# A change to a kernel

A Trainium2 kernel in raw Bass for eight cores. Each change is traced through the code before it is run; then its result is given, and at the end why.

## The inputs

From the reference program:

~~~python
D_MODEL = 1024
BATCH = 1
SEQ = 1024
DEPTH = 1
GRID_W = 64
CTX_LEN = 256
N_MLA_HEADS = 8
MLA_Q_RANK = 256
MLA_KV_RANK = 128
MLA_NOPE_DIM = 64
MLA_ROPE_DIM = 32
MLA_QK_DIM = MLA_NOPE_DIM + MLA_ROPE_DIM
MLA_V_DIM = 64
N_GLA_HEADS = 4
GLA_DK = 64
GLA_DV = 128
GLA_GATE_RANK = 16
GLA_GATE_NORM = 16.0
GLA_CHUNK = 64
D_FF = 2816
MACARON_WEIGHT = 0.5
Q_BLOCK = 128
ROPE_BASE = 10000.0
EPS = 1e-6
N_MOD = 9
D_MLA_OUT = N_MLA_HEADS * MLA_V_DIM
D_GLA_OUT = N_GLA_HEADS * GLA_DV
D_MIX = D_MLA_OUT + D_GLA_OUT
IN_SPLITS = (MLA_Q_RANK, MLA_KV_RANK + MLA_ROPE_DIM, N_GLA_HEADS * GLA_DK, N_GLA_HEADS * GLA_DK,
             D_GLA_OUT, D_GLA_OUT, 2 * GLA_GATE_RANK)
D_IN = 256 + 160 + 256 + 256 + 512 + 512 + 32
kernel_name = "hybrid_mla_gla_macaron_dit_block"
_drawn_inputs = setup_inputs
def setup_inputs(seed: int = 0) -> dict:
    key = jax.random.key(seed)
    ks = jax.random.split(key, 24)
    f32 = jnp.float32
    nrm = lambda k, shape, s: jax.random.normal(k, shape, f32) * s
    L, D = DEPTH, D_MODEL
    return {
        "x": nrm(ks[0], (BATCH, SEQ, D), 1.0),
        "c": nrm(ks[1], (BATCH, D), 1.0),
        "ctx": nrm(ks[2], (BATCH, CTX_LEN, D), 1.0),
        "c_ctx": nrm(ks[3], (D,), 1.0),
        "w_ada": nrm(ks[4], (L, D, N_MOD * D), 0.5 * D ** -0.5),
        "b_ada": nrm(ks[5], (L, N_MOD * D), 0.02),
        "norm_pre": 1.0 + nrm(ks[6], (L, 3, D), 0.05),
        "norm_post": 1.0 + nrm(ks[7], (L, 3, D), 0.05),
        "ffn1_w_in": nrm(ks[8], (L, D, 2 * D_FF), D ** -0.5),
        "ffn1_w_out": nrm(ks[9], (L, D_FF, D), D_FF ** -0.5),
        "ffn2_w_in": nrm(ks[10], (L, D, 2 * D_FF), D ** -0.5),
        "ffn2_w_out": nrm(ks[11], (L, D_FF, D), D_FF ** -0.5),
        "w_in": nrm(ks[12], (L, D, D_IN), D ** -0.5),
        "mla_q_norm": 1.0 + nrm(ks[13], (L, MLA_Q_RANK), 0.05),
        "mla_w_qb": nrm(ks[14], (L, MLA_Q_RANK, N_MLA_HEADS * MLA_QK_DIM), MLA_Q_RANK ** -0.5),
        "mla_kv_norm": 1.0 + nrm(ks[15], (L, MLA_KV_RANK), 0.05),
        "mla_w_kvb": nrm(ks[16], (L, MLA_KV_RANK, N_MLA_HEADS * (MLA_NOPE_DIM + MLA_V_DIM)), MLA_KV_RANK ** -0.5),
        "gla_w_a_fwd": nrm(ks[17], (L, GLA_GATE_RANK, N_GLA_HEADS * GLA_DK), GLA_GATE_RANK ** -0.5),
        "gla_b_a_fwd": nrm(ks[18], (L, N_GLA_HEADS * GLA_DK), 0.1),
        "gla_w_a_bwd": nrm(ks[19], (L, GLA_GATE_RANK, N_GLA_HEADS * GLA_DK), GLA_GATE_RANK ** -0.5),
        "gla_b_a_bwd": nrm(ks[20], (L, N_GLA_HEADS * GLA_DK), 0.1),
        "gla_norm": 1.0 + nrm(ks[21], (L, GLA_DV), 0.05),
        "w_out": nrm(ks[22], (L, D_MIX, D), D_MIX ** -0.5),
    }
def setup_inputs(seed=0):
    import zlib
    import numpy as np
    out = dict(_drawn_inputs(seed))
    spreads = {}
    factors = {'norm_post': 2.913,
     'mla_q_norm': 8.0,
     'mla_kv_norm': 8.0,
     'gla_b_a_fwd': 6.474,
     'gla_b_a_bwd': 6.363,
     'gla_norm': 20.797}
    for name, (base, spread) in spreads.items():
        noise = np.random.default_rng([zlib.crc32(name.encode()), seed]).standard_normal(out[name].shape)
        drawn = base * np.exp(spread * noise) if base else spread * noise
        out[name] = __import__('jax').numpy.asarray(drawn.astype(out[name].dtype))
    for name, factor in factors.items():
        out[name] = (out[name] * factor).astype(out[name].dtype)
    return out
~~~

## The kernel

This version passes the check below. Parts that the changes do not touch are left out, as marked.

~~~python
from contextlib import ExitStack
import numpy as np
import concourse.bass as bass
from concourse import mybir
CORES = 8
P = 128
D = 1024
DK = D // P
LAT = 1024
CTX = 256
TOK = LAT + CTX
FF = 2816
# ... lines 13 to 16 left out
GH, GDK, GDV, GRANK = 4, 64, 128, 16
GATES = GH * GDK
# ... lines 19 to 21 left out
BANK = 512
# ... lines 23 to 42 left out
def build(nc, x_t, cond, cond_cols, w_shift, w_ada, b_ada, pre, post, f1_in, f1_out, f2_in, f2_out, w_ks, w_tm, w_ow,
          rope_wa, consts_d, mask_d, gnorm_d, w_qb, w_kvb, w_out, out):
    with ExitStack() as ctx:
# ... lines 46 to 141 left out
        kv_own = put("kv_own", [P, 3 * GATES], F32, at=kb(8))
        tm_hi = put("tm_hi", [P, DK, 3 * GATES], F32R, at=kb(11))
        gnorm_row = put("gnorm_row", [P, GDV], F32, at=kb(39))
        gla_zero = put("gla_zero", [P, GATES], F32, at=kb(35))
        gla_tot = put("gla_tot", [P, GATES], F32)
        gla_tf1 = put("gla_tf1", [P, GATES], F32)
        gla_carry = put("gla_carry", [P, GATES], F32)
        la = put("la", [P, 4, 2 * GATES], F32, at=kb(40))
        later = put("later", [P, 4, 2 * GATES], F32)
        kd = put("kd", [P, 4, GH, 2, GDK], F32)
        decayed = put("decayed", [P, 2, 2 * GATES], F32)
        zt = put("zt", [P, 2, 2 * GATES], F32)
        assert plan["at"] == kb(72)
        tm_raw = put("tm_raw", [P, DK, 3 * GATES], F32, at=kb(120))
        tm_lo = put("tm_lo", [P, DK, 3 * GATES], F32R, at=kb(120))
# ... lines 157 to 168 left out
        kv_ring = put("kv_ring", [P, 4, 3 * GATES], F32, at=kb(177))
        zo = put("zo", [P, 4, P], F32, at=kb(153))
# ... lines 171 to 177 left out
        gk = put("gk", [P, 2, P], F32)
# ... lines 179 to 314 left out
        def ada_unit(dve, n):
# ... lines 316 to 321 left out
            if n == len(UNITS) - 1:
                dve.wait_ge(ada_mul, ADA_A + n + 1)
                ada_gains(dve, 2, 5, slice(0, 2), (1,), (0,))
                dve.wait_ge(gains_done, 3)
                ada_gains(dve, 5, 9, slice(0, 1), (2,), (1, 2))
# ... lines 327 to 337 left out
        def ada_a_finish(dve):
            dve.wait_ge(ada_mul, ADA_A)
            dve.wait_ge(consts_in, CONSTS)
            ada_gains(dve, 1, 2, slice(0, 2), (0,), ())
# ... lines 342 to 385 left out
        def norm_square(act, q, n, k):
# ... lines 387 to 396 left out
            elif n == SUMMED and k < 2:
# ... lines 398 to 610 left out
        def product(pe, n, i):
# ... lines 612 to 618 left out
            elif i == 0:
# ... lines 620 to 626 left out
        def context_product(pe, n, tile):
# ... lines 628 to 631 left out
            elif tile:
                pe.wait_ge(s_lo_s, entry(n + 1, 0))
            elif n % 2:
# ... lines 635 to 687 left out
        def u_store(sp, n, b):
# ... lines 689 to 695 left out
            elif b == 1:
                sp.wait_ge(ut_s, turned + 1)
                row(3, u4_f[:, :], 1)
            elif b == 2:
# ... lines 700 to 705 left out
            elif b == 3:
# ... lines 707 to 999 left out
        def y_load(sp, s):
# ... lines 1001 to 1003 left out
            elif s == 1:
                sp.wait_ge(s_lo_s, entry(H, 0))
            elif s == 3:
                sp.wait_ge(p_mm, steps_before(H - 1) + STEP_OF[4] + 1)
            elif s == 5:
                sp.wait_ge(p_mm, steps_before(H - 1) + STEP_OF[5] + 1)
            elif s == 6:
                sp.wait_ge(p_mm, steps_before(H))
            elif s == 7:
                sp.wait_ge(u_s, adds_before(H))
                rows_out(sp, 1, H // 2)
            elif s == 8:
                for b in range(5):
                    rows_out(sp, b, H // 2)
            elif s >= YL + YC_RING:
                y_read(sp, s - YC_RING)
            elif s >= YL:
                y_read(sp, (69, 73, 73, 73, 74, 76)[s - YL])
            elif s >= Y_RING:
# ... lines 1023 to 1066 left out
        def y_claim(pe, q, m):
# ... lines 1068 to 1072 left out
            elif q == 1:
# ... lines 1074 to 1077 left out
            elif q == 2:
# ... lines 1079 to 1083 left out
        def y_latent(pe, s):
# ... lines 1085 to 1088 left out
            for m in range(4):
                if p == 0:
                    y_claim(pe, q, m)
                x = slice(m * P, (m + 1) * P)
# ... lines 1093 to 1098 left out
        def y_context(pe, s):
# ... lines 1100 to 1103 left out
            for m in range(DK):
# ... lines 1105 to 1108 left out
                x = slice(m * P, (m + 1) * P)
# ... lines 1110 to 1122 left out
        def y_add(dve, q, part=range(4)):
            def plus(out, a, b):
                dve.tensor_tensor(out, a, bank[:, b], ALU.add).then_inc(u_s, 1)
            for m in part:
# ... lines 1127 to 1131 left out
                elif q == 2:
                    dve.wait_ge(u_s, U_ADDS + m + 1)
                    plus(low, low, m)
                elif q == 3:
                    dve.wait_ge(u_s, U_ADDS + 4 + m + 1)
                    plus(high, low, 4 + m)
                elif q == 4:
                    dve.wait_ge(u_s, U_ADDS + 8 + m + 1)
                    plus(res[0][:, 4 + m], high, m)
                elif q == 5:
# ... lines 1142 to 1155 left out
        def many(kind, *n):
            return [(kind, i) for i in n]
        TM_LOADS = DK // 2
        TM_ORDER = (1, 2, 3, 4, 5, 6, 7, 0)
        def mixed():
# ... lines 1161 to 1190 left out
            at(C + 7, *many("h", 0, 1))
            at(C + 14, *many("hc", 0, 1))
            at(C + 16, *many("owl", 0, 1))
            at(C + 20, *many("ow", 0, 1))
            order = []
            for s in range(NY):
# ... lines 1197 to 1201 left out
                for x in range(Y_RING, NY):
                    if s == (x - Y_RING if x < YL else (71, 73, 73, 73, 74, 76)[x - YL] if x < YL + YC_RING else
                             x - YC_RING):
                        order.append(("ld", x))
                if YL + 4 <= s + 4 < NY:
                    order.append(("ldu", s + 4))
            parts = [("kq", (c, m, k)) for c in (0, 1) for m in range(2) for k in range(DK)]
            def some(n):
                nonlocal order, parts
                order, parts = order + parts[:n], parts[n:]
            order += [("x", (2, k)) for k in range(DK)] + many("owl", 2, 3) + many("tml", *range(TM_LOADS))
            order += [("sq", (3, 6)), ("ps", (3, 5)), ("sq", (3, 7)), ("ps", (3, 6)), ("ev", 4), ("ev", 5),
                      ("ps", (3, 7)), ("root", 3), ("ev", 6), ("ev", 7), ("own", 0), ("own", 1), *many("owl", 4, 5)]
            for k in range(DK + 2):
                order.append(("sc", (3, k)))
                if k < DK:
                    order.append(("sq", (4, k)))
                if 1 <= k <= DK:
                    order.append(("ps", (4, k - 1)))
                some(1)
            order.append(("root", 4))
            for k in range(DK):
                order.append(("sc", (4, k)))
                if k:
                    order.append(("sq", (5, k - 1)))
                if k >= 2:
                    order.append(("ps", (5, k - 2)))
                some(1)
            order += [("ow", 2), ("sq", (5, DK - 1)), ("ps", (5, DK - 2)), ("ow", 3), ("ps", (5, DK - 1)), ("root", 5),
                      ("ow", 4), ("ow", 5), ("kvc", 0), ("sidec", 0)]
            for r in range(2, 6):
                order += [("own", r), ("owl", r + 4)]
            for k in range(DK + 6):
                if 2 <= k < DK + 4:
                    order.append(("owh", 4 + k))
                if k < DK + 2:
                    order.append(("sc", (5, k)))
                if 3 <= k < DK + 5:
                    order.append(("owd", 3 + k))
                if 2 <= k < DK + 2:
                    order += [("kq", (2, m, k - 2)) for m in range(2)]
                if k >= 4:
                    order.append(("own", 2 + k))
                    if 6 + k < 2 * DK:
                        order.append(("owl", 6 + k))
                if 6 <= k < DK + 5:
                    order.append(("ts", k - 6))
                some(1)
            assert not parts
            order += [("ts", DK - 1), ("kvc", 2), ("sidec", 2), ("oac", 0), ("ogc", 0), ("kvc", 1), ("sidec", 1)]
            return order
        RAW, OW_SLOTS = 4, 4
        MIX = mixed()
        ROWS_AT = {2: (0,), 4: (1,), 6: (2,), 7: (3,)}
# ... lines 1256 to 1268 stand in the diff
            [("t", HEADS - 1), ("pv", HEADS - 2), ("wo", 0), ("wo", 1), ("pv", HEADS - 1), ("g1", 0), ("mT", 0),
             ("wo", 2), ("wo", 3), ("g1", 1)])
        SIDE_ORDER = (1, 3, 2)
        turns, had = {}, [0] * 8
        def turn(name, b):
            turns[name] = b, had[b]
            had[b] += 1
        six = 0
        for kind, i in MIX + STEPS:
            if kind == "y":
                if i == YL:
                    for b in range(4, 8):
                        turn(("yc", b), b)
            elif kind == "own":
                if i % DK == 0:
                    turn(("oa" if i < DK else "og", 0), 6 if i < DK else 7)
            elif kind == "kq":
                c, m, k = i
                if k == 0:
# ... lines 1288 to 1296 stand in the diff
            elif kind in ("z", "E", "S", "T", "kvs", "V", "qT", "pv", "o"):
                turn((kind, i), 6 + six % 2)
                six += 1
            elif kind == "row":
                turn((kind, i, 0), 6)
                turn((kind, i, 1), 7)
        wide, wide_turns = 0, {}
        for kind, i in STEPS:
            if kind in ("q", "K", "s", "t", "mT"):
                wide_turns[kind, i] = (wide % 2, wide // 2)
                wide += 1
        bank_full = [sem(f"bank_full{b}") for b in range(8)]
        bank_free = [sem(f"bank_free{b}") for b in range(8)]
        wide_full = [sem(f"wide_full{b}") for b in range(2)]
        wide_free = [sem(f"wide_free{b}") for b in range(2)]
        def claim(pe, name):
            b, n = turns[name]
            if n:
                pe.wait_ge(bank_free[b], n)
            return bank[:, b]
        def full(eng, name):
            b, n = turns[name]
            eng.wait_ge(bank_full[b], n + 1)
            return bank[:, b]
        def freed(eng, name):
            b, n = turns[name]
            eng.wait_ge(bank_free[b], n + 1)
        def b_full(name):
            return bank_full[turns[name][0]]
        def b_free(name):
            return bank_free[turns[name][0]]
        def kq_bank(name, c):
            t0 = CTX if name == "side" and c == 2 else 0
            return bank[:, turns[name, c][0], t0:t0 + CHUNKS[c][1]]
        def wide_claim(pe, name):
            g, n = wide_turns[name]
            if n:
                pe.wait_ge(wide_free[g], n)
            else:
                for b in range(3 * g, 3 * g + 3):
                    pe.wait_ge(bank_free[b], had[b])
            return bank[:, 3 * g:3 * g + 3]
# ... lines 1339 to 1351 left out
        wq_in, wkv_in, mask_in, rope_in, gnorm_in = (sem(f"{n}_in") for n in ("wq", "wkv", "mask", "rope", "gnorm"))
# ... lines 1353 to 1374 left out
        HALVES = (slice(0, DK // 2), slice(DK // 2, DK))
# ... lines 1376 to 1378 left out
        wa = rope[0:2 * GRANK + 1, 0:2 * GATES]
# ... lines 1380 to 1400 left out
        def later_f(c, i):
            if i == len(SLOTS[c]) - 1:
                return gla_tot[:, :] if c == 2 else gla_zero[:, :]
            return later[:, i, 0:GATES]
        def later_b(c, i):
            if i == 0:
                return (gla_zero[:, :], later[:, 0, GATES:], gla_carry[:, :])[c]
            return later[:, i, GATES:]
# ... lines 1409 to 1426 left out
        def second_sync(sp):
# ... lines 1428 to 1438 left out
            for kind, i in MIX:
                if kind == "ld":
# ... lines 1441 to 1461 left out
            full(sp, ("gk", 7))
# ... lines 1463 to 1474 left out
            wide_done(sp, ("K", HEADS // 2 - 1))
# ... lines 1476 to 1494 left out
        def second_tensor(pe):
# ... lines 1496 to 1501 left out
                last.then_inc(b_full(("h", i)), 1)
            def kq(c, m, k):
                name, w = ("kv", "side")[m], CHUNKS[c][1]
                if k == 0 and not (m and c == 2):
                    claim(pe, (name, c))
                acc = kq_bank(name, c)
                if c == 0 and m == 0 and k == 0:
                    pe.wait_ge(ks_lo_s, KS_LOADS)
                if c == 2:
                    pe.wait_ge(n2.lo, 2 * DK + k + 1)
                elif k == 0:
                    pe.wait_ge(n2.lo, DK * (c + 1))
                x = slice(m * P, (m + 1) * P)
                last = split3(pe, acc, (ks_hi[:, k, x], ks_lo[:, k, x]), (a_hi[c][:, k], a_lo[c][:, k]),
                              k == 0 and (c < 2 or m == 0), k == DK - 1 and (c < 2 or m == 1))
                if k == DK - 1:
                    last.then_inc(b_full((name, c)), 1)
            def own_col(r):
                name, k = ("oa" if r < DK else "og", 0), r % DK
                acc = claim(pe, name) if k == 0 else bank[:, turns[name][0]]
                pe.wait_ge(ow_lo_s, r + 1)
                last = split3(pe, acc, (a_hi[0][:, k, 0:P], a_lo[0][:, k, 0:P]),
                              split_of(KS_LOADS + r)[0:2], k == 0, k == DK - 1)
                last.then_inc(ow_mm if k < DK - 1 else b_full(name), 1)
            def gT(_):
                acc = claim(pe, ("gT", 0))
                pe.wait_ge(own_out, 1)
                for p in range(2):
                    last = pe.transpose(acc[:, p * P:(p + 1) * P], gq_tok[:, p * P:(p + 1) * P], ident)
                last.then_inc(b_full(("gT", 0)), 1)
            def kT(_):
                acc = claim(pe, ("kT", 0))
                freed(pe, ("gk", 0))
                for p in range(2):
                    last = pe.transpose(acc[:, p * P:(p + 1) * P], kv_own[:, p * P:(p + 1) * P], ident)
                last.then_inc(b_full(("kT", 0)), 1)
            def zo_(_):
                acc = claim(pe, ("zo", 0))
                pe.wait_ge(rope_in, 16)
                pe.wait_ge(own_ones, 1)
                pe.wait_ge(ga_out, 1)
                for i in range(4):
# ... lines 1544 to 1553 stand in the diff
                            pe.wait_ge(tm_lo_s, i + 1)
                        last = split3(pe, acc, (a_hi[c][:, k, x], a_lo[c][:, k, x]),
                                      (tm_hi[:, k, cols], tm_lo[:, k, cols]), i == 0, i == DK - 1)
                    last.then_inc(b_full((name, t)), 1)
            def lv(l):
                if l < LEVELS:
                    pe.wait_ge(lv_mul, l + 1)
                else:
                    pe.wait_ge(diag_mul, 1)
                for hh in range(2):
                    acc = claim(pe, ("lv", l, hh))
                    r = slice(64 * hh, 64 * hh + 64)
                    for p in range(2):
                        k_of = gk[r, p] if l == LEVELS else k_lev[r, l % 2, p]
                        last = pe.matmul(acc[:, p * P:(p + 1) * P], k_of, q_lev[r, l % 2, p], start=True, stop=True)
                    last.then_inc(b_full(("lv", l, hh)), 1)
            def z(t):
                acc = claim(pe, ("z", t))
                pe.wait_ge(ga_out, SIDE_ORDER[chunk_of(t)])
                pe.matmul(acc, side[0:2 * GRANK + 1, t * P:(t + 1) * P], wa, start=True, stop=True)\
                    .then_inc(b_full(("z", t)), 1)
            def E(t):
                c, i = index(t)
                acc = claim(pe, ("E", t))
                freed(pe, ("z", SLOTS[c][-1]))
                freed(pe, ("z", SLOTS[c][-2]))
                pe.wait_ge(gla_r, c + 1)
                for d, rest in ((0, later_f(c, i)), (1, later_b(c, i))):
                    x = slice(d * GATES, (d + 1) * GATES)
                    pe.matmul(acc[:, x], tri[:, d], la[:, i, x], start=True, stop=False)
                    last = pe.matmul(acc[:, x], ones[:, :], rest, start=False, stop=True)
                last.then_inc(b_full(("E", t)), 1)
            def T(_):
                acc = claim(pe, ("T", 0))
                pe.wait_ge(gla_r, 2)
                for h in range(GH):
                    last = pe.matmul(acc[0:GDK, h:h + 1], gla_tf1[:, h * GDK:(h + 1) * GDK], ones[:, 0:1], start=True,
                                     stop=True)
                last.then_inc(b_full(("T", 0)), 1)
            def S(c):
                acc = claim(pe, ("S", c))
                pe.wait_ge(kd_out, 2 * SLOTS[c][-1])
                for t in SLOTS[c]:
                    freed(pe, ("gv", t))
                for h in range(GH):
                    for i, t in enumerate(SLOTS[c]):
                        x = slice(GATES + h * GDV, GATES + (h + 1) * GDV)
                        last = pe.matmul(acc[:, h * GDV:(h + 1) * GDV], flat(kd[:, i, h]), kv_tok(t)[:, x],
                                         start=(i == 0), stop=(i == len(SLOTS[c]) - 1))
                last.then_inc(b_full(("S", c)), 1)
            def o(_):
                acc = claim(pe, ("o", 0))
                for hh in range(2):
                    freed(pe, ("lv", LEVELS, hh))
                pe.wait_ge(qd_mul, 4)
                freed(pe, ("S", 2))
                freed(pe, ("gv", 0))
                for h in range(GH):
                    x = acc[:, h * GDV:(h + 1) * GDV]
                    pe.matmul(x, attn[:, h % 2, h // 2], kv_own[:, GATES + h * GDV:GATES + (h + 1) * GDV], start=True,
# ... lines 1614 to 1616 left out
            def kvs(c):
                t0, w, _ = CHUNKS[c]
                acc = claim(pe, ("kvs", c))
                pe.wait_ge(kv_squared, 1)
                pe.matmul(acc[:, 0:w], ones[:, :], kv_sq[:, t0:t0 + w], start=True, stop=True)\
                    .then_inc(b_full(("kvs", c)), 1)
            def qT(_):
                acc = claim(pe, ("qT", 0))
# ... lines 1625 to 1627 left out
                last.then_inc(b_full(("qT", 0)), 1)
            def q(_):
# ... lines 1630 to 1632 left out
                for h in range(HEADS):
                    x = slice(h * P, (h + 1) * P)
# ... lines 1635 to 1638 left out
            def V(t):
                acc = claim(pe, ("V", t))
                pe.wait_ge(wkv_lo_s, 1)
                pe.wait_ge(kvn_lo_s, 1)
                x = slice(t * P, (t + 1) * P)
                split3(pe, acc, (kvn_hi[:, x], kvn_lo[:, x]), (wkv_hi[:, BANK:], wkv_lo[:, BANK:]), True, True)\
                    .then_inc(b_full(("V", t)), 1)
            def K(pr):
                acc = wide_claim(pe, ("K", pr))
                pe.wait_ge(wkv_lo_s, 1)
                pe.wait_ge(kvn_lo_s, 1)
                x = slice(pr * P, (pr + 1) * P)
# ... lines 1651 to 1653 left out
                last.then_inc(w_full(("K", pr)), 1)
            def s(h):
# ... lines 1656 to 1658 left out
                if h % 2:
                    wide_freed(pe, ("K", h // 2))
# ... lines 1661 to 1663 left out
                    last = split3(pe, acc[:, c, 0:w], (q_hi[0:QK, h], q_lo[0:QK, h]),
                                  (k_hi[0:QK, h % 2, t0:t0 + w], k_lo[0:QK, h % 2, t0:t0 + w]), True, True)
                last.then_inc(w_full(("s", h)), 1)
            def t_(h):
                acc = flat(wide_claim(pe, ("t", h)))
                wide_freed(pe, ("s", h))
                for t in range(TILES):
                    x = slice(t * P, (t + 1) * P)
                    last = pe.transpose(acc[:, x], probs[:, h % 2, x], ident)
                last.then_inc(w_full(("t", h)), 1)
            def pv(h):
                acc = claim(pe, ("pv", h))
                wide_freed(pe, ("t", h))
                freed(pe, ("V", TILES - 1))
                freed(pe, ("V", TILES - 2))
                x = slice(h * VD, (h + 1) * VD)
                for t in range(TILES):
                    k = slice(t * P, (t + 1) * P)
                    both = acc[:, 0:2 * VD].rearrange("p (a v) -> p a v", v=VD)
                    pe.matmul(both, p_hi[h % 2][:, k], v_parts[:, :, t, x], start=t == 0, stop=False)
                    last = pe.matmul(acc[:, 0:VD], p_lo[h % 2][:, k], v_hi[:, t, x], start=False, stop=t == TILES - 1)
                last.then_inc(b_full(("pv", h)), 1)
            def row(i):
                pe.wait_ge(gains_done, 4)
                col = (gain_post[:, 1], gain_pre[:, 2], mods[:, 6], gain_post[:, 2])[i]
                for half in range(2):
                    acc = claim(pe, ("row", i, half))
                    for k in range(4):
                        last = pe.matmul(acc[:, k * P:(k + 1) * P],
                                         col[:, 4 * half + k, 0:1].to_broadcast([P, P]), ident, start=True, stop=True)
                    last.then_inc(b_full(("row", i, half)), 1)
            def turned(acc, src):
                for k in range(DK):
                    last = pe.transpose(acc[:, k * P:(k + 1) * P], src[:, k * P:(k + 1) * P], ident)
                return last
            def mT(_):
                acc = flat(wide_claim(pe, ("mT", 0)))
                for name in (("pv", HEADS - 1), ("pv", HEADS - 2), ("o", 0)):
                    freed(pe, name)
                turned(acc, mix).then_inc(w_full(("mT", 0)), 1)
            def skip(_):
# ... lines 1705 to 1711 stand in the diff
            assert wide % 2 == 0
            pe.wait_ge(wide_free[0], wide // 2)
            y = flat(bank[:, 0:2])
            for k in range(DK):
                pe.wait_ge(wo_lo_s, k + 1)
                pe.wait_ge(m_lo_s, 1)
                for c in range(2):
                    x = slice(c * BANK, (c + 1) * BANK)
                    last = split3(pe, y[:, x], (m_hi[:, k], m_lo[:, k]), (wo_hi[k % WO][:, x], wo_lo[k % WO][:, x]),
                                  k == 0, k == DK - 1)
                last.then_inc(wo_mm, 1)
            for x in range(2):
                pe.wait_ge(own_sum, x + 2)
                for k in range(4):
                    last = pe.transpose(bank[:, 3 + x, k * P:(k + 1) * P], tmp[:, x * BANK + k * P:x * BANK + (k + 1) * P],
                                        ident)
                last.then_inc(aT_mm, 1)
            def hidden2(g):
                acc = bank[:, g % 2]
                if g >= 2:
                    pe.wait_ge(u2_s, g - 1)
                for k in range(DK):
                    if k % 4 == 0:
                        if g == 0:
                            pe.wait_ge(m_lo_s, 2 + k // 4)
                        pe.wait_ge(g1_lo_s, 2 * g + 1 + k // 4)
                    last = split3(pe, acc, (m_hi[:, k], m_lo[:, k]), (g1_hi[g % 2][:, k], g1_lo[g % G_SLOTS][:, k]),
                                  k == 0, k == DK - 1)
                last.then_inc(h2_mm, 1)
            def turn2(g):
                pe.wait_ge(u2_s, g + 1)
                acc = bank[:, 2 + g % 2]
                if g >= 2:
                    pe.wait_ge(u2_lo_s, g - 1)
                for i in range(2):
                    last = pe.transpose(acc[:, i * P:(i + 1) * P], u2[:, g % 2, i * P:(i + 1) * P], ident)
                last.then_inc(t2_mm, 1)
            def project2(g):
                pe.wait_ge(u2_lo_s, g + 1)
                for i in range(2):
                    pe.wait_ge(g2_lo_s, 2 * g + 1 + i)
                    for c in range(2):
                        x = slice(c * BANK, (c + 1) * BANK)
# ... lines 1755 to 1769 left out
        def second_scalar(act):
# ... lines 1771 to 1779 left out
            def h(i):
                if i == 0:
                    act.wait_ge(n2.scaled, 2 * DK)
                    full(act, ("h", 1))
                src = full(act, ("h", i))
                copy(h_tok[:, i * BANK:(i + 1) * BANK], src).then_inc(b_free(("h", i)), 1)
            def kv(c):
                t0, w, _ = CHUNKS[c]
                full(act, ("side" if c == 2 else "kv", c))
                copy(kvx[:, t0:t0 + w], kq_bank("kv", c)).then_inc(b_free(("kv", c)), 1)
            def side_(c):
                t0, w, _ = CHUNKS[c]
                full(act, ("side", c))
                copy(side[0:2 * GRANK, t0:t0 + w], kq_bank("side", c)[0:2 * GRANK]).then_inc(ga_out, 1)
            def oa(_):
                src = full(act, ("oa", 0))
                copy(own[:, 0:BANK], src).then_inc(own_out, 1)
                act.wait_ge(own_out, 1)
                link(act, "act", act.activation(src[:, 0:QRANK], src[:, 0:QRANK], ACT.Square, accum_out=stat("qa")))
                root("qa", QRANK).then_inc(b_free(("oa", 0)), 1)
            def og(_):
                src = full(act, ("og", 0))
                act.activation(gg, src, ACT.Silu).then_inc(b_free(("og", 0)), 1)
                act.preload_act_table_set(EXP_LN)
            def ts(i):
                k = TM_ORDER[i]
                if i == 0:
                    act.wait_ge(n2.scaled, 4 * DK)
                if k == 7:
                    act.wait_ge(n2.scaled, 5 * DK + 3)
                if k == 0:
                    own_read(act, 3 * OW_SLOTS)
                landed, loads = tm_in[k // 2]
                act.wait_ge(landed, 16 * (loads + 1))
                copy(tm_hi[:, k], tm_raw[:, k]).then_inc(tm_hi_s, 1)
            def gT(_):
                src = full(act, ("gT", 0))
                copy(flat(gq[:, :, :]), src[:, 0:2 * P]).then_inc(b_free(("gT", 0)), 1)
            def kT(_):
                src = full(act, ("kT", 0))
                copy(flat(gk[:, :, :]), src[:, 0:2 * P]).then_inc(b_free(("kT", 0)), 1)
            def zo_(_):
# ... lines 1822 to 1833 stand in the diff
                if l < LEVELS:
                    act.wait_ge(lv_dif, l + 1)
                    d = flat(diff[:, l % 2])
                    act.activation(d, d, ACT.Exp, scale=1 / GATE_NORM).then_inc(lv_exp, 1)
            def qd(_):
                act.wait_ge(zo_cum, 2)
                act.activation(flat(zo[:, :, :]), flat(cum[:, :, :]), ACT.Exp, scale=1 / GATE_NORM).then_inc(qd_exp, 1)
            def z(t):
                if t == 1:
                    full(act, ("gk", 3))
                if t > 2:
                    freed(act, ("z", t - 2))
                src = full(act, ("z", t))
                softplus(zt[:, t % 2], src).then_inc(z_sp, 1)
            def E(t):
                if t > 2:
                    act.wait_ge(kd_out, 2 * (t - 2))
                src = full(act, ("E", t))
                act.activation(decayed[:, t % 2], src, ACT.Exp, scale=1 / GATE_NORM).then_inc(b_free(("E", t)), 1)
            def T(_):
                src = full(act, ("T", 0))
                act.activation(stat("decay", 0, GH)[0:GDK], src[0:GDK, 0:GH], ACT.Exp, scale=1 / GATE_NORM)\
                    .then_inc(b_free(("T", 0)), 1)
            def kvs(c):
                t0, w, _ = CHUNKS[c]
                if c == 0:
                    full(act, ("gk", 7))
                    for x in (("kv", 0), ("kv", 1), ("side", 2)):
                        freed(act, x)
                    act.activation(kv_sq[:, :], kvx[:, :], ACT.Square).then_inc(kv_squared, 1)
                src = full(act, ("kvs", c))
                r = kv_r[:, t0:t0 + w]
                link(act, "act", act.activation(r, src[:, 0:w], ACT.Ln, bias=eps[:, :], scale=1.0 / KVRANK))
                act.activation(r, r, ACT.Exp, scale=-0.5).then_inc(b_free(("kvs", c)), 1)
            def wq(_):
                act.wait_ge(wq_in, 16)
                full(act, ("gk", 7))
                copy(wq_hi[:, :, :], wq_raw[:, :, :]).then_inc(wq_hi_s, 1)
            def wkv(_):
                act.wait_ge(wkv_in, 16)
                for hh in range(2):
                    freed(act, ("lv", LEVELS, hh))
                act.wait_ge(qd_mul, 4)
                copy(wkv_hi[:, :], wkv_raw[:, :]).then_inc(wkv_hi_s, 1)
            def qT(_):
                freed(act, ("qT", 0))
                copy(qn_hi[:, :, :], qn[:, :, :]).then_inc(qn_hi_s, 1)
            def kvn(_):
# ... lines 1882 to 1888 left out
            def rot(_):
# ... lines 1890 to 1893 left out
            def V(t):
                src = full(act, ("V", t))
                copy(v_hi[:, t], src).then_inc(v_hi_s, 1)
            def K(pr):
                src = wide_done(act, ("K", pr))
# ... lines 1899 to 1903 left out
            def exp(h):
# ... lines 1905 to 1912 left out
                if h >= 2:
                    full(act, ("pv", h - 2))
                copy(p_hi[h % 2][:, :], src).then_inc(p_hi_s, 1)
            def o(_):
                src = full(act, ("o", 0))
                junk = flat(kd[:, 0, 0])
                for h in range(GH):
                    link(act, "act", act.activation(junk, src[:, h * GDV:(h + 1) * GDV], ACT.Square,
                                                    scale=GDK ** -0.5, accum_out=stat("o", h)))
                r = stat("o", 0, GH)
                link(act, "act", act.activation(r, r, ACT.Ln, bias=eps[:, :], scale=1.0 / GDV))
                act.activation(r, r, ACT.Exp, scale=-0.5).then_inc(o_root, 1)
            def row(i):
                if i == 0:
                    freed(act, ("o", 0))
                for half in range(2):
                    src = full(act, ("row", i, half))
                    dst = rows[:, i] if i < 3 else row_last[:, :]
                    copy(dst[:, half * BANK:(half + 1) * BANK], src).then_inc(b_free(("row", i, half)), 1)
            def mT(_):
                src = wide_done(act, ("mT", 0))[:, 0:D]
                copy(flat(m_hi[:, :, :]), src).then_inc(m_hi_s, 1)
            def wo(k):
                if k == 0:
                    act.wait_ge(wo_in, 16 * DK)
                    full(act, ("pv", HEADS - 2))
                if k == WO - 1:
                    full(act, ("pv", HEADS - 1))
                if k >= WO:
                    act.wait_ge(wo_mm, k - WO + 1)
                copy(wo_hi[k % WO][:, :], wo_raw[:, k]).then_inc(wo_hi_s, 1)
            def g1_high(g, halves=HALVES):
                if halves[0] is HALVES[0]:
                    loaded(act, g1_in, g)
                    if g == 0:
                        wide_done(act, ("s", HEADS - 1))
                    if g == 1:
                        act.wait_ge(wo_lo_s, DK)
                    if g >= 2:
                        act.wait_ge(h2_mm, g - 1)
                for x in halves:
# ... lines 1954 to 1960 stand in the diff
                hi, _, src = split_of(KS_LOADS + r)
                act.wait_ge(raw_in[(KS_LOADS + r) % RAW], 16 * ((KS_LOADS + r) // RAW + 1))
                if r >= OW_SLOTS:
                    own_read(act, r - OW_SLOTS)
                copy(hi, src).then_inc(ow_hi_s, 1)
            def scaled_(x):
                n, k = x
                kind, c = n2.steps[n]
                if kind == "pre" and 1 <= k <= DK:
                    norm_high(act, n2, c, k - 1)
            mix_do = {"w": lambda s: y_high(act, s), "sq": lambda x: norm_square(act, n2, *x),
                      "pa": lambda x: y_copy(act) if x[0] == 0 else None, "root": lambda n: norm_root(act, n2, n), "sc": scaled_, "hc": h, "ow": own_high, "owh": own_high, "kvc": kv,
                      "sidec": side_, "oac": oa, "ogc": og, "ts": ts}
            act.preload_act_table_set(EXP_LN)
            for kind, i in MIX:
                mix_do.get(kind, skip)(i)
            for kind, i in STEPS:
                do.get(kind, skip)(i)
            for k in range(4, DK):
                wo(k)
            def g2_high(g):
                loaded(act, g2_in, g)
                if g == 0:
                    act.wait_ge(wo_mm, DK)
                if g >= 2:
                    act.wait_ge(y2_mm, g - 1)
                copy(g2_hi[:, g % 2], g2_raw[g % G_SLOTS][:, :, :]).then_inc(g2_hi_s, 1)
            y = flat(bank[:, 0:2])
            act.wait_ge(wo_mm, DK)
            act.activation(sq_junk[:, :], y, ACT.Square, accum_out=stat("y")).then_inc(own_sq, 1)
            act.wait_ge(own_sq, 1)
            root("y", D).then_inc(own_root, 1)
            g2_high(0)
            act.wait_ge(own_sum, 1)
            link(act, "act", act.activation(sq_junk[:, :], h_tok[:, :], ACT.Square, accum_out=stat("h")))
            root("h", D).then_inc(own_root, 1)
            act.preload_act_table_set("silu_and_others")
            for x in range(2):
                act.wait_ge(aT_mm, x + 1)
                copy(flat(m_hi[:, HALVES[x]]), bank[:, 3 + x]).then_inc(m_hi_s, 1)
            g1_high(1)
# ... lines 2002 to 2034 left out
        def second_vector(dve, minus, own_low):
            def side_(c):
# ... lines 2037 to 2040 left out
                r, sine = slice(NOPE, QK), slice(QK, P)
# ... lines 2042 to 2056 left out
            def zo_(_):
                src = full(dve, ("zo", 0))
                dve.wait_ge(zo_sp, 1)
                logs = flat(diff[:, 0])
                dve.scalar_tensor_tensor(out=logs, in0=src, scalar=0.0, in1=flat(zo[:, :, :]), op0=ALU.min,
                                         op1=ALU.subtract).then_inc(b_free(("zo", 0)), 1)
                freed(dve, ("zo", 0))
# ... lines 2064 to 2069 left out
            def ld(l):
# ... lines 2071 to 2074 left out
                if l == LEVELS:
                    for hh in range(2):
                        full(dve, ("lv", l - 2, hh))
                    freed(dve, ("gT", 0))
# ... lines 2079 to 2089 left out
            def lv(l):
                if l == 1:
                    dve.wait_ge(filled, CONST_FILLS + 4)
                for hh in range(2):
                    src = full(dve, ("lv", l, hh))[:, 0:2 * P]
                    dst = flat(attn[:, hh])
                    if l:
                        freed(dve, ("lv", l - 1, hh))
# ... lines 2098 to 2100 left out
                    ins.then_inc(b_free(("lv", l, hh)), 1)
# ... lines 2102 to 2108 left out
            def qd(_):
                dve.wait_ge(qd_exp, 1)
                q_of = q_dec[:, :, :].rearrange("p (a b) t -> p a b t", b=2)
                for d in range(2):
                    for hh in range(2):
                        r = slice(64 * hh, 64 * hh + 64)
                        dve.tensor_tensor(q_of[64 * d:64 * d + 64, :, hh], zo[r, 2 * d:2 * d + 2], gq[r],
                                          ALU.mult).then_inc(qd_mul, 1)
            def z(t):
# ... lines 2118 to 2120 left out
                if c and i == 0:
                    full(dve, ("E", t - 1))
                    full(dve, ("E", t - 2))
                dve.scalar_tensor_tensor(out=la[:, i], in0=src, scalar=0.0, in1=zt[:, t % 2], op0=ALU.min,
                                         op1=ALU.subtract).then_inc(b_free(("z", t)), 1)
            def R(c):
                m = len(SLOTS[c])
                before, after = slice(0, GATES), slice(GATES, 2 * GATES)
# ... lines 2129 to 2146 left out
            def E(t):
                c, i = index(t)
                freed(dve, ("E", t))
                freed(dve, ("gk", t))
                if c and i == 0:
                    full(dve, ("S", c - 1))
                k_of = kv_tok(t)[:, 0:GATES].rearrange("p (h k) -> p h k", k=GDK)
                for d in range(2):
                    e = decayed[:, t % 2, d * GATES:(d + 1) * GATES].rearrange("p (h k) -> p h k", k=GDK)
                    dve.scalar_tensor_tensor(out=kd[:, i, :, d], in0=k_of, scalar=flag(d, t), in1=e, op0=ALU.mult,
                                             op1=ALU.mult).then_inc(kd_out, 1)
            def S(c):
                src = full(dve, ("S", c))
                whole = flat(state[:, :, :])
                if c:
                    freed(dve, ("S", c - 1))
# ... lines 2163 to 2165 left out
                elif c == 1:
                    freed(dve, ("T", 0))
# ... lines 2168 to 2172 left out
                ins.then_inc(b_free(("S", c)), 1)
            def o(_):
# ... lines 2175 to 2178 left out
                for h in range(GH):
                    x = slice(h * GDV, (h + 1) * GDV)
# ... lines 2181 to 2184 left out
            def kvn(_):
                for c in range(NCH):
                    freed(dve, ("kvs", c))
# ... lines 2188 to 2191 left out
            def wq(_):
                dve.wait_ge(wq_hi_s, 1)
                minus(wq_lo[:, :, :], wq_raw[:, :, :], wq_hi[:, :, :]).then_inc(wq_lo_s, 1)
            def wkv(_):
                dve.wait_ge(wkv_hi_s, 1)
                minus(wkv_lo[:, :], wkv_raw[:, :], wkv_hi[:, :]).then_inc(wkv_lo_s, 1)
            def qT(_):
                src = full(dve, ("qT", 0))
                full(dve, ("gk", 7))
                for k in range(2):
                    ins = dve.tensor_scalar(qn[:, k], src[:, k * P:(k + 1) * P], qk_norm[:, k:k + 1], None, ALU.mult)
                ins.then_inc(b_free(("qT", 0)), 1)
                dve.wait_ge(qn_hi_s, 1)
                minus(qn_lo[:, :, :], qn[:, :, :], qn_hi[:, :, :]).then_inc(qn_lo_s, 1)
            def q(_):
                src = wide_done(dve, ("q", 0))[:, 0:HEADS * P].rearrange("p (h t) -> p h t", t=P)
                r, sine = slice(NOPE, QK), slice(QK, P)
# ... lines 2209 to 2216 left out
            def V(t):
                src = full(dve, ("V", t))
                dve.wait_ge(v_hi_s, t + 1)
                minus(v_lo[:, t], src, v_hi[:, t]).then_inc(b_free(("V", t)), 1)
            def K(pr):
                src = wide_done(dve, ("K", pr))
                for hh in range(2):
                    dve.wait_ge(k_hi_s, 2 * pr + hh + 1)
                    minus(k_lo[0:NOPE, hh], src[hh * NOPE:(hh + 1) * NOPE, 0:TOK], k_hi[0:NOPE, hh])\
                        .then_inc(w_free(("K", pr)) if hh else k_lo_s, 1)
# ... lines 2227 to 2234 left out
            def pv(h):
# ... lines 2236 to 2238 left out
                x = slice(h * VD, (h + 1) * VD)
# ... lines 2240 to 2279 left out
            do = {"zo": zo_, "ld": ld, "g1": lambda i: g1_low(0, (i,)), "lv": lv, "G": G, "qd": qd, "z": z, "R": R,
                  "E": E, "S": S, "o": o, "kvn": kvn, "wq": wq, "wkv": wkv, "qT": qT, "q": q, "V": V, "K": K,
# ... lines 2282 to 2284 left out
            for kind, i in STEPS:
                do.get(kind, skip)(i)
# ... lines 2287 to 2307 left out
            for x in range(2):
                cols = slice(x * BANK, (x + 1) * BANK)
                dve.scalar_tensor_tensor(out=tmp[:, cols], in0=tmp[:, cols], scalar=stat("h"), in1=rows[:, 2, cols],
# ... lines 2311 to 2338 left out
        def second_pool(pool):
# ... lines 2340 to 2361 left out
            freed(pool, ("gT", 0))
            freed(pool, ("kT", 0))
            for l in range(LEVELS):
                s = P // 2 >> l
                pool.wait_ge(lv_exp, l + 1)
                if l >= 2:
                    for hh in range(2):
                        full(pool, ("lv", l - 2, hh))
                f, b = (halves(flat(diff[:, l % 2, 2 * d:2 * d + 2]), s) for d in range(2))
                q, k, ql, kl = (halves(flat(x), s) for x in (gq[:, :, :], gk[:, :, :], q_lev[:, l % 2], k_lev[:, l % 2]))
# ... lines 2372 to 2470 left out
def lay_out(x, c, ctx, c_ctx, w_ada, b_ada, norm_pre, norm_post, ffn1_w_in, ffn1_w_out, ffn2_w_in, ffn2_w_out, w_in,
# ... lines 2472 to 2476 left out
    a["w_ada"] = w_ada[0][:, D:].T.reshape(8 * DK, P, D)
# ... lines 2478 to 2484 left out
    at = np.cumsum([0, QRANK, KVRANK, ROPE, GATES, GATES, GH * GDV, GH * GDV, 2 * GRANK])
# ... lines 2486 to 2502 left out
    wa = np.zeros((2 * GRANK + 1, 2 * GATES), w_in.dtype)
    wa[:GRANK, :GATES], wa[GRANK:2 * GRANK, GATES:] = gla_w_a_fwd[0], gla_w_a_bwd[0]
# ... lines 2505 to 2507 left out
    for core in range(CORES):
        order = (np.arange(LAT) + core * P) % LAT
        own = {"x_t": np.concatenate([x[0][order], ctx[0]]).T.reshape(DK, P, TOK).transpose(1, 0, 2)}
        table = rope_table()[:, order]
        table[:2 * GRANK + 1, :2 * GATES] = wa
# ... lines 2513 to 2542 left out
~~~

## The check

Each version is built for the chip and then run in the instruction-level simulator with its race detector on. The run must end, and the outputs must be finite and agree with the reference within bounds. A version can fail by a data race, a semaphore race, a deadlock, NaN or inf, wrong values, a read of memory that it has not written, or a refusal by the build. The simulator fills memory that was never written with NaN and refuses most reads of bytes that still belong to an earlier tile.

## Change 1, to the kernel above

~~~diff
--- before.py
+++ after.py
@@ -1256,13 +1256,14 @@
         STEPS = (
             [("tm", 0), ("gT", 0), ("zo", 0), ("kT", 0), ("ld", 0), ("ld", 1), ("tm", 1), ("lv", 0), ("ld", 2), ("G", 0),
              ("tm", 2), ("lv", 1), ("ld", 3), ("tm", 3), ("lv", 2), ("ld", 4)] +
-            [("z", 1), ("z", 2), ("lv", 3), ("ld", 5), ("z", 3), ("R", 0), ("tm", 4)] + many("E", 1, 2, 3) +
+            [("z", 1), ("z", 2), ("lv", 3), ("ld", 5), ("tmv", 4), ("z", 3), ("R", 0), ("tmk", 4)] + many("E", 1, 2, 3) +
             [("lv", 4), ("ld", 6), ("tm", 5), ("S", 0), ("z", 4), ("z", 5), ("lv", 5), ("ld", 7), ("tm", 6), ("z", 6),
-             ("z", 7), ("lv", 6), ("R", 1), ("lv", 7), ("qd", 0), ("tm", 7)] + many("E", 4, 5, 6, 7) +
-            [("kvs", 0), ("kvs", 1), ("tm", 8), ("T", 0), ("S", 1), ("z", 8), ("z", 9), ("kvs", 2), ("qT", 0), ("R", 2),
-             ("wq", 0), ("wkv", 0), ("kvn", 0), ("tm", 9), ("rot", 0), ("K", 0), ("q", 0)] + many("E", 8, 9) +
-            many("V", 0, 1) + [("s", 0)] + many("V", 2, 3) + [("max", 0), ("exp", 0), ("S", 2)] + many("V", 4, 5) +
-            [("s", 1)] + many("V", 6, 7) + [("max", 1), ("exp", 1)] + many("V", 8, 9) + [("K", 1), ("t", 0), ("o", 0)] +
+             ("z", 7), ("lv", 6), ("R", 1), ("tm", 7), ("lv", 7), ("qd", 0)] + many("E", 4, 5, 6, 7) +
+            [("tmv", 8), ("kvs", 0), ("kvs", 1), ("tmk", 8), ("T", 0), ("S", 1), ("tmv", 9), ("z", 8), ("z", 9), ("tmk", 9),
+             ("kvs", 2), ("qT", 0), ("R", 2), ("wq", 0), ("wkv", 0), ("kvn", 0), ("rot", 0), ("q", 0)] +
+            many("E", 8, 9) + [("K", 0)] + many("V", 0, 1) + [("s", 0)] + many("V", 2, 3) +
+            [("max", 0), ("exp", 0), ("S", 2)] + many("V", 4, 5) +
+            [("s", 1)] + many("V", 6, 7) + [("max", 1), ("exp", 1), ("K", 1)] + many("V", 8, 9) + [("t", 0), ("o", 0)] +
             [x for h in range(2, HEADS) for x in [("s", h), ("max", h)] +
              ([("K", h // 2 + 1), ("exp", h), ("pv", h - 2), ("t", h - 1)] if h % 2 and h < HEADS - 1 else
               [("exp", h), *many("row", *ROWS_AT.get(h, ())), ("t", h - 1), ("pv", h - 2)])] +
@@ -1288,9 +1289,11 @@
                     turn((("kv", "side")[m], c), ((2, 4, 2), (3, 5, 2))[m][c])
             elif kind in ("h", "gT", "zo", "kT"):
                 turn((kind, i), {"h": 2 + i, "gT": 4, "zo": 5, "kT": 4}[kind])
-            elif kind == "tm":
-                turn(("gv", i), 2 * (i % 2))
-                turn(("gk", i), 2 * (i % 2) + 1)
+            elif kind in ("tm", "tmv", "tmk"):
+                if kind != "tmk":
+                    turn(("gv", i), 2 * (i % 2))
+                if kind != "tmv":
+                    turn(("gk", i), 2 * (i % 2) + 1)
             elif kind == "lv":
                 turn(("lv", i, 0), 4)
                 turn(("lv", i, 1), 5)
@@ -1544,10 +1547,11 @@
                     last = pe.matmul(acc[:, i * P:(i + 1) * P], wa[:, i * P:(i + 1) * P],
                                      side[0:2 * GRANK + 1, 0:P], start=True, stop=True)
                 last.then_inc(b_full(("zo", 0)), 1)
-            def tm(t):
+            def tm(t, parts=("gv", "gk")):
                 c = chunk_of(t)
                 x = slice(t * P - CHUNKS[c][0], (t + 1) * P - CHUNKS[c][0])
-                for name, cols in (("gv", slice(GATES, 3 * GATES)), ("gk", slice(0, GATES))):
+                for name in parts:
+                    cols = slice(GATES, 3 * GATES) if name == "gv" else slice(0, GATES)
                     acc = claim(pe, (name, t))[:, 0:cols.stop - cols.start]
                     for i, k in enumerate(TM_ORDER):
                         if t == 0:
@@ -1705,7 +1709,8 @@
                 pass
             do = {"h": h, "kq": lambda x: kq(*x), "own": own_col, "y": lambda s: y_product(pe, s), "ps": lambda x: norm_sum(pe, n2, *x),
                   "sum": lambda n: norm_total(pe, n2, n), "gT": gT, "kT": kT, "zo": zo_,
-                  "tm": tm, "lv": lv, "z": z, "E": E, "T": T, "S": S, "o": o, "kvs": kvs, "qT": qT, "q": q, "V": V,
+                  "tm": tm, "tmv": lambda t: tm(t, ("gv",)), "tmk": lambda t: tm(t, ("gk",)),
+                  "lv": lv, "z": z, "E": E, "T": T, "S": S, "o": o, "kvs": kvs, "qT": qT, "q": q, "V": V,
                   "K": K, "s": s, "t": t_, "pv": pv, "row": row, "mT": mT}
             for kind, i in MIX + STEPS:
                 do.get(kind, skip)(i)
@@ -1822,12 +1827,16 @@
                 src = full(act, ("zo", 0))
                 softplus(flat(zo[:, :, :]), src).then_inc(zo_sp, 1)
             def tm(t):
+                tmv(t)
+                tmk(t)
+            def tmv(t):
                 if t == 1:
                     act.wait_ge(ow_lo_s, 2 * DK)
                 if t > 4:
                     full(act, ("S", chunk_of(t - 4)))
                 src = full(act, ("gv", t))
                 copy(kv_tok(t)[:, GATES:], src).then_inc(b_free(("gv", t)), 1)
+            def tmk(t):
                 src = full(act, ("gk", t))
                 copy(kv_tok(t)[:, 0:GATES], src[:, 0:GATES]).then_inc(b_free(("gk", t)), 1)
             def ld(l):
@@ -1954,7 +1963,8 @@
                     copy(g1_hi[g % 2][:, x], g1_raw[g % G_SLOTS][:, x]).then_inc(g1_hi_s, 1)
             def skip(_):
                 pass
-            do = {"gT": gT, "kT": kT, "zo": zo_, "tm": tm,
+            do = {"gT": gT, "kT": kT, "zo": zo_, "tm": tm, "tmv": lambda t: tmv(t) if t != 8 else None,
+                  "tmk": lambda t: tm(t) if t == 8 else tmk(t),
                   "ld": ld, "g1": lambda i: g1_high(0, HALVES[i:i + 1]), "qd": qd, "z": z, "E": E, "T": T, "kvs": kvs, "wq": wq, "wkv": wkv, "qT": qT, "kvn": kvn,
                   "q": q, "rot": rot, "V": V, "K": K, "exp": exp, "t": t_, "o": o, "row": row, "mT": mT, "wo": wo}
             def own_high(r):
~~~

### Trace

1. Hunks, in order.
- STEPS: `("tm", 4)` becomes `tmv 4`, `z 3`, `R 0`, `tmk 4`. `tm 7` moves ahead of `lv 7`/`qd`. `tm 8` splits around `kvs 0/1`. `tm 9` moves ahead of `kvs 2` and splits around `z 8`, `z 9`. `q 0` now precedes `K 0`, with `E 8/9` between them. `K 1` precedes `V 8/9`.
- Turns: gv and gk are counted per part, banks 0 to 3.
- PE `tm`: a `parts` argument.
- PE table: `tmv`, `tmk`.
- ACT `tm`: split into `tmv` (both waits and the gv copy) and `tmk` (the gk copy).
- ACT table: `tmv` skips t=8; `tmk` runs all of `tm(8)`.

2. Turn counters. Do gv and gk each keep one turn? `if kind != "tmk"` registers gv and `if kind != "tmv"` registers gk, so gv4 lies in bank 0, gk4 in bank 1, gv8/gk8 in 0/1 and gv9/gk9 in 2/3. Tiles stay in ascending order, so each bank's sequence numbers are the old ones. PE still sends one `b_full((name, t))` per part, and ACT one `b_free` per part. Tile 8 gets exactly one of each on ACT, because `tmv` returns None and `tmk` calls `tm(8)`.

3. Banks 6/7 alternate through `six % 2` over z, E, S, T, kvs, V, qT, pv, o. The old tail is kvs0, kvs1, T0, S1, z8, z9, kvs2, qT, E8, E9, V0. With the tm, K and q entries removed, the new list reads the same. Near the head, z1, z2, z3, E1 also stays. Every parity is kept.

4. Tile 4. PE issues lv3, gv4, z3, gk4; ACT issues ld5, gv4, z3, gk4. The gv4 claim wants gv2's free in bank 0, which ACT gave in tm2. ACT `tmv(4)` has t > 4 false, so no S wait applies, and `full(gv, 4)` is satisfied before PE needs ACT again. z3 on ACT waits `freed(z, 1)` from DVE, which precedes it in DVE's list. No cycle. Could the gv4 copy hit live bytes in the ring? `kv_ring` has four tiles; the first reuse appears guarded by `full(act, ("S", chunk_of(t - 4)))` from t=5. The body of `kv_tok` and any older tenant at kb(177) are left out; only z3 was removed from ahead of this copy on ACT.

5. Consumers of the split. DVE `E(4)` waits `freed(gk, 4)`, sent by `tmk`. PE `S(1)` waits `freed(pe, ("gv", t))` and `kd_out` 14, the latter implying that gk was read. Each part has its own waiter, so separating gk from gv exposes no unwritten half.

6. Tile 7 before lv7. PE: z7, lv6, gv7, gk7, lv7. The bank 2 and 3 claims want gv5/gk5 freed, done by ACT at tm5. ACT tm7 wants `full(S, 0)`, since 7-4=3 is in chunk 0; PE issued S0 long before. lv6 on PE needs `lv_mul` 7, fed through Pool by ACT's `lv_exp` from ld6, earlier in ACT's list than tm7. lv7 uses banks 4/5 and waits `diag_mul`; nothing from it is required by tm7. `full(gk, 7)` on SP, ACT and DVE merely passes earlier, and still after PE completes that read.

7. Tile 8. Would ACT block on S1 before the work which S1 needs? ACT's list is E4..E7, (tmv8 skipped), kvs0, kvs1, tm8. tm8 waits `full(S, 1)` because 8-4=4 is in chunk 1. PE's list is gv8, kvs0, kvs1, gk8, T0, S1. gv8/gk8 claim banks 0/1 freed at tm6. kvs0 needs `kv_squared`, sent by ACT before tm8. T0 takes kvs0's bank and S1 takes kvs1's; both frees come from ACT kvs ahead of tm8. S1's `kd_out` 14 comes from DVE E4..E7, whose ACT exponentials are also earlier. S1 fills and ACT resumes. Had ACT run `tmv(8)` at its own entry, S1 would have needed the unissued kvs; the None closes that.

8. Tile 9. PE: S1, gv9, z8, z9, gk9. ACT: tm8, T0, gv9, z8, z9, gk9. gv9 claims bank 2 after gv7's free. z8 takes T0's bank, freed by ACT T0 before gv9. z9 takes S1's bank, freed by DVE S1, which needs T0's free and S0's; both exist. gk9 takes bank 3 after gk7. ACT gv9 waits S1 full, and the later gk9 copy sits behind it in the same function order, so ring bytes of tile 5 have been consumed.

9. Activation source lifetimes. Moving tile 9 earlier puts its reads of `a_hi[2]`, `tm_hi` and `tm_lo` ahead of kvs2, wq, wkv and kvn; that narrows overlap with later tenants. Delaying gk8 past kvs0/kvs1 does not pass the old position, as old tm8 followed both.

10. Wide groups. The old order was K0 (group 0), q0 (group 1); the new is q0 (group 0, turn 0), K0 (group 1, turn 0), s0 (0,1), s1 (1,1), K1 (0,2), t0 (1,2). Does q0's first claim cover banks 0-2? `wide_claim` waits `bank_free[b], had[b]` for b=0,1,2: the last are gv8, gk8, gv9, all freed by ACT before its q entry. K0 covers 3-5: gk9, and lv7's two halves freed by DVE. q uses 1024 columns and K 1280, within 1536 either way. Helpers look up `wide_turns`, so nothing is fixed to a group except the final `wide_free[0]`, and the total remains even with an unchanged tail.

11. Does q need K0, or K need q? PE `K` waits `wkv_lo_s` and `kvn_lo_s`, both before q in the lists. The waits of PE and ACT q and part of DVE q are left out; the printed q result unpacks `wide_done(dve, ("q", 0))` only. s1 waits `wide_freed(K, 0)`, group 1 turn 0, satisfied by DVE K0 before s1's claim of the same group. s0's waits are left out, but q0 and K0 both still precede it everywhere.

12. K1 before V8. Its claim needs two frees of group 0: q0 and s0, the second belonging to head 0's softmax, already listed. K1 overwrites `k_hi[:, hh]`, which s0 and s1 read; both scores are issued before K1, as before, and the guards in ACT's K are left out but are keyed by name. DVE K1 waits `k_hi_s` 3 and 4 from ACT K1, at the same place in ACT's list. V8/V9 keep banks, and `v_hi_s` keeps its order. PE pv still waits V8 and V9, which come before pv0.

13. Python names: ACT `tm` calls `tmv`/`tmk` defined later in the same function, before any call. PE's `cols` for gk is `slice(0, GATES)`, width 256; gv has 512, one bank. Operands are unchanged.

14. Weighing: no printed wait closes a cycle, and no bank or semaphore count goes wrong. The riskiest access is ACT's overwrite of tile 4's ring slot by tile 8, closed by `full(act, ("S", chunk_of(t - 4)))` placed after kvs1. Remaining doubt lies in the unprinted q and K waits. The forecast is a pass.

Verdict before the run: it passes the check (chance of passing: 82 in 100).

### Result

The version passed the check. It also gave the right result on a Trainium2 chip.

## Why change 1 passed

A near version deadlocked:

~~~text
DeadlockException: Deadlock detected!
simulate(): machine quiescent with 11 timeline(s) still parked — deadlock:
  Core 0: PE waits for ACT, ACT waits for PE.
  Core 0: PE is stuck at I-10178 (Matmult, kernel.py:1625): kv_squared (Sem214) is 0 and must be >= 1. ACT I-3829 (Activation, kernel.py:1872) would add 1, but comes 4 instructions after I-3823, where ACT is stuck.
  Core 0: ACT is stuck at I-3823 (EventSemaphore, just before kernel.py:1777): bank_full6 (Sem168) is 10 and must be >= 12. PE I-10181 (Matmult, kernel.py:1625) would add 1, but comes 2 instructions after I-10178, where PE is stuck; 18 more instructions would add to it.
[cut]
~~~

From that version to this one:

~~~diff
--- before.py
+++ after.py
@@ -1964,5 +1964,6 @@
             def skip(_):
                 pass
-            do = {"gT": gT, "kT": kT, "zo": zo_, "tm": tm, "tmv": tmv, "tmk": tmk,
+            do = {"gT": gT, "kT": kT, "zo": zo_, "tm": tm, "tmv": lambda t: tmv(t) if t != 8 else None,
+                  "tmk": lambda t: tm(t) if t == 8 else tmk(t),
                   "ld": ld, "g1": lambda i: g1_high(0, HALVES[i:i + 1]), "qd": qd, "z": z, "E": E, "T": T, "kvs": kvs, "wq": wq, "wkv": wkv, "qT": qT, "kvn": kvn,
                   "q": q, "rot": rot, "V": V, "K": K, "exp": exp, "t": t_, "o": o, "row": row, "mT": mT, "wo": wo}
~~~

The risky place is tile 8's ring-slot reuse on ACT. `tmv` holds `full(act, ("S", chunk_of(t - 4)))`, which for t=8 is S(1). In STEPS `("tmv", 8)` stands before `kvs 0` and `kvs 1`, while S(1) stands after both.

In the near version ACT ran `tmv(8)` at that entry. Its stop, `bank_full6` 10 against 12, fits S(1). In the six-sequence kvs0 falls in bank 7, and kvs1 and S(1) in bank 6, so kvs1 would make 11 and S(1) 12. I-10181 is thus likely kvs1's matmul. PE was stuck at I-10178, likely kvs0, on `kv_squared`. The ACT `kvs(0)` that adds it, I-3829, came behind I-3823. PE could not pass kvs0 to reach S(1), and ACT could not pass the S(1) wait.

The passing version maps ACT's `tmv` to `None` for t=8 and lets `"tmk"` call `tm(8)`. ACT then sends `kv_squared` and frees both kvs banks before it waits for S(1). PE may still compute gv8 early, since bank 0 was freed after gv6. The slot guard stays, so tile 4 is not overwritten early.

The rule comes from the code and the message: an in-order queue must not wait on work whose producer needs a later entry of that same queue.

The trace in hindsight. The forecast was right. Step 7 decided it: it listed ACT's and PE's orders around tile 8, placed T0 in kvs0's bank and S1 in kvs1's, and said that `tmv(8)` at its own entry would have needed the unissued kvs. The near version's message shows exactly that cycle. Steps 4, 11 and 12 left doubts on left-out bodies: `kv_tok`, older tenants of the ring, the waits of q and s0, and ACT's K. The pass in the simulator and the right result on the chip settle them for this version, though the lines themselves stay unseen.

To carry over. When one step is split so that part of it runs earlier in a list shared by several engines, check on each engine every wait that moves with that part: its producer must not stand behind an entry that needs a later instruction of the waiting engine.
